# A change to a kernel

A Trainium2 kernel in Tile. Each change is traced through the code before it is run; then its result is given, and at the end why.

## The inputs

From the reference program:

~~~python
D_MODEL = 2048
BATCH = 1
SEQ = 512
DEPTH = 1
DEC_BATCH = 1
DEC_SEQ = 64
PAST_LEN = 512
CHUNK = 64
N_HEADS = 8
HEAD_DIM = 128
ATTN_W = N_HEADS * HEAD_DIM
CONV_GROUPS = 8
CONV_CH = D_MODEL - ATTN_W
CONV_WIDTH = 3
IN_COLS = 3 * ATTN_W + 3 * CONV_CH
D_FF = ((8 * D_MODEL + 3 * 256 - 1) // (3 * 256)) * 256
QBLOCK = 128
EPS = 1e-6
kernel_name = "stick_breaking_shortconv_hybrid_stream_step"
_drawn_inputs = setup_inputs
def setup_inputs(seed: int = 0) -> dict:
    key = jax.random.key(seed)
    ks = jax.random.split(key, 20)
    f32 = jnp.float32
    nrm = lambda k, shape, s: jax.random.normal(k, shape, f32) * s
    return {
        "x_prompt": nrm(ks[0], (BATCH, SEQ, D_MODEL), 1.0),
        "x_sample": nrm(ks[1], (DEC_BATCH, DEC_SEQ, D_MODEL), 1.0),
        "cache_k": nrm(ks[2], (DEPTH, DEC_BATCH, PAST_LEN, N_HEADS, HEAD_DIM), 1.0),
        "cache_v": nrm(ks[3], (DEPTH, DEC_BATCH, PAST_LEN, N_HEADS, HEAD_DIM), 1.0),
        "state_conv": nrm(ks[4], (DEPTH, DEC_BATCH, CONV_WIDTH - 1, CONV_CH), 1.0),
        "g_norm1": 1.0 + nrm(ks[5], (DEPTH, D_MODEL), 0.01),
        "w_in": nrm(ks[6], (DEPTH, D_MODEL, IN_COLS), D_MODEL ** -0.5),
        "g_q": 1.0 + nrm(ks[7], (DEPTH, HEAD_DIM), 0.01),
        "g_k": 1.0 + nrm(ks[8], (DEPTH, HEAD_DIM), 0.01),
        "conv_w": nrm(ks[9], (DEPTH, CONV_WIDTH, CONV_CH), CONV_WIDTH ** -0.5),
        "g_attn_out": 1.0 + nrm(ks[10], (DEPTH, ATTN_W), 0.01),
        "g_conv_out": 1.0 + nrm(ks[11], (DEPTH, CONV_CH), 0.01),
        "w_out": nrm(ks[12], (DEPTH, D_MODEL, D_MODEL), D_MODEL ** -0.5),
        "g_norm2": 1.0 + nrm(ks[13], (DEPTH, D_MODEL), 0.01),
        "w_gate": nrm(ks[14], (DEPTH, D_MODEL, D_FF), D_MODEL ** -0.5),
        "w_up": nrm(ks[15], (DEPTH, D_MODEL, D_FF), D_MODEL ** -0.5),
        "w_down": nrm(ks[16], (DEPTH, D_FF, D_MODEL), D_FF ** -0.5),
    }
def setup_inputs(seed=0):
    import zlib
    import numpy as np
    out = dict(_drawn_inputs(seed))
    spreads = {}
    factors = {'g_norm1': 3.739,
     'g_q': 8.0,
     'g_k': 5.404,
     'g_attn_out': 47.129,
     'g_conv_out': 43.536,
     'g_norm2': 31.593,
     'state_conv': 3.977}
    for name, (base, spread) in spreads.items():
        noise = np.random.default_rng([zlib.crc32(name.encode()), seed]).standard_normal(out[name].shape)
        drawn = base * np.exp(spread * noise) if base else spread * noise
        out[name] = __import__('jax').numpy.asarray(drawn.astype(out[name].dtype))
    for name, factor in factors.items():
        out[name] = (out[name] * factor).astype(out[name].dtype)
    return out
~~~

## The kernel

This version passes the check below.

~~~python
import heapq
import math
from contextlib import ExitStack
import concourse.bass as bass
import concourse.tile as tile
from concourse import mybir
from concourse.masks import make_identity
from concourse._compat import with_exitstack
F32 = mybir.dt.float32
F32R = mybir.dt.float32r
AF = mybir.ActivationFunctionType
ALU = mybir.AluOpType
PSUM = bass.MemoryType.PSUM
P = 128
TP = 512
TS = 64
T = TP + TS
HALF = T // 2
HALVES = ((0, HALF), (HALF, T))
D = 2048
KD = D // P
NH = 8
AW = NH * P
NG = 8
CW = NG * P
FF = 5632
NFF = FF // P
CH = 4
EPS = 1e-6
NEG = -1.0e30
QB = TP // P
class Pipeline:
    def __init__(self):
        self.now, self.seq, self.heap = 0, 0, []
    def spawn(self, gen, delay=0):
        self.seq += 1
        heapq.heappush(self.heap, (self.now + delay, self.seq, gen))
    def run_due(self):
        while self.heap and self.heap[0][0] <= self.now:
            gen = heapq.heappop(self.heap)[2]
            try:
                self.spawn(gen, next(gen))
            except StopIteration:
                pass
    def tick(self):
        self.now += 1
        self.run_due()
    def flush(self):
        while self.heap:
            self.now = max(self.now, self.heap[0][0])
            self.run_due()
@with_exitstack
def tile_hybrid_stream_step(
    ctx: ExitStack,
    tc: tile.TileContext,
    x_prompt, x_sample, cache_k, cache_v, state_conv, g_norm1, w_in, g_q, g_k, conv_w,
    g_attn_out, g_conv_out, w_out, g_norm2, w_gate, w_up, w_down,
    y_prompt, y_sample, k_prompt, v_prompt, conv_prompt, k_sample, v_sample, conv_sample,
):
    nc = tc.nc
    mm = nc.tensor.matmul
    xp, xs = x_prompt[0], x_sample[0]
    ck, cv = cache_k[0, 0], cache_v[0, 0]
    w_in, w_out, w_gate, w_up, w_down = w_in[0], w_out[0], w_gate[0], w_up[0], w_down[0]
    yp, ys = y_prompt[0], y_sample[0]
    kp, vp, ks, vs = k_prompt[0, 0], v_prompt[0, 0], k_sample[0, 0], v_sample[0, 0]
    ctx.enter_context(tc.manual_schedule(engines={mybir.EngineType.PE}))
    nc.scalar.preload_act_table_set("natural_log_exp_and_others")
    const = ctx.enter_context(tc.tile_pool(name="const", bufs=1, side="left"))
    wpool = ctx.enter_context(tc.tile_pool(name="wpool", bufs=2, side="left"))
    rpool = ctx.enter_context(tc.tile_pool(name="rpool", bufs=1, side="left"))
    tmp = ctx.enter_context(tc.tile_pool(name="tmp", bufs=2, side="left"))
    xt_dram = tc.dram_tile([KD, P, T], F32, name="xt_dram")
    ps_pj = ctx.enter_context(tc.tile_pool(name="ps_pj", bufs=3, space=PSUM))
    specs = []
    def col_chunk(w, col):
        specs.append((w[:, col : col + P].rearrange("(k p) c -> p k c", p=P), KD, P))
    for h in range(NH):
        for j in range(3):
            col_chunk(w_in, j * AW + h * P)
    for g in range(NG):
        for j in (1, 2, 0):
            col_chunk(w_in, 3 * AW + j * CW + g * P)
    for half in range(2):
        for c in range(D // 256):
            specs.append((w_out[half * AW : (half + 1) * AW, c * 256 : (c + 1) * 256]
                          .rearrange("(k p) c -> p k c", p=P), NH, 256))
    def down_specs(c):
        for d in range(D // 512):
            specs.append((w_down[c * CH * P : (c + 1) * CH * P, d * 512 : (d + 1) * 512]
                          .rearrange("(k p) c -> p k c", p=P), CH, 512))
    NCHK = NFF // CH
    ff_order = []
    for c in range(NCHK):
        for j in range(CH):
            ff_order.append(("gu", c * CH + j))
            if j == 0 and c > 0:
                ff_order.append(("down", c - 1))
    ff_order.append(("down", NCHK - 1))
    for kind, i in ff_order:
        if kind == "gu":
            col_chunk(w_gate, i * P)
            col_chunk(w_up, i * P)
        else:
            down_specs(i)
    ready = []
    def weight_tiles(i):
        src, nk, ncol = specs[i]
        raw = wpool.tile([P, 2048], F32, tag="raw", name=f"raw{i}")
        hi = wpool.tile([P, 2048], F32R, tag="whi", name=f"whi{i}")
        lo = wpool.tile([P, 2048], F32R, tag="wlo", name=f"wlo{i}")
        ready.append((hi.rearrange("p (k c) -> p k c", k=nk), lo.rearrange("p (k c) -> p k c", k=nk)))
        return raw, hi, lo, raw.rearrange("p (k c) -> p k c", k=nk), src
    def weight_parts(raw, hi, lo, a, b, lo_eng):
        nc.scalar.copy(out=hi[:, a:b], in_=raw[:, a:b])
        lo_eng.tensor_tensor(out=lo[:, a:b], in0=raw[:, a:b], in1=hi[:, a:b].bitcast(F32), op=ALU.subtract)
    def emit_weight(i):
        raw, hi, lo, raw3, src = weight_tiles(i)
        nc.sync.dma_start(out=raw3, in_=src)
        for a in (0, 1024):
            weight_parts(raw, hi, lo, a, a + 1024, nc.vector)
    pos = [0]
    def next_weight():
        i = pos[0]
        pos[0] += 1
        while len(ready) < min(i + 2, len(specs)):
            emit_weight(len(ready))
        out = ready[i]
        ready[i] = None
        return out
    pipe = Pipeline()
    def step(ps, whi, wlo, csl, xhi, xlo, k, nk, a, b):
        for n, (w_, x_) in enumerate(((whi, xhi), (wlo, xhi), (whi, xlo))):
            mm(ps, w_[:, k, csl], x_[:, k, a:b], start=(k == 0 and n == 0), stop=(k == nk - 1 and n == 2))
    def product(ps, whi, wlo, csl, xhi, xlo, nk, a, b):
        for k in range(nk):
            step(ps, whi, wlo, csl, xhi, xlo, k, nk, a, b)
            pipe.tick()
    def split(hi, lo, src, lo_eng=None):
        nc.scalar.copy(out=hi, in_=src)
        (lo_eng or nc.vector).tensor_tensor(out=lo, in0=src, in1=hi.bitcast(F32), op=ALU.subtract)
    ident = const.tile([P, P], F32, name="ident")
    make_identity(nc, ident)
    onef = const.tile([P, P], F32, name="onef")
    nc.vector.memset(onef, 1.0)
    oner = const.tile([P, P], F32R, name="oner")
    nc.vector.tensor_copy(oner, onef)
    neg1r = const.tile([P, P], F32R, name="neg1r")
    nc.vector.tensor_scalar(out=neg1r, in0=onef, scalar1=-1.0, scalar2=None, op0=ALU.mult)
    neg1f = const.tile([P, P], F32, name="neg1f")
    nc.vector.memset(neg1f, -1.0)
    trif = const.tile([P, P], F32, name="trif")
    nc.gpsimd.affine_select(out=trif, in_=neg1f, compare_op=ALU.is_ge, fill=0.0, base=0,
                            pattern=[[-1, P]], channel_multiplier=1)
    trir = const.tile([P, P], F32R, name="trir")
    nc.vector.tensor_copy(trir, trif)
    m01 = const.tile([P, P], F32, name="m01")
    nc.gpsimd.affine_select(out=m01, in_=onef, compare_op=ALU.is_ge, fill=0.0, base=-1,
                            pattern=[[1, P]], channel_multiplier=-1)
    mneg = const.tile([P, P], F32, name="mneg")
    nc.vector.tensor_scalar(out=mneg, in0=m01, scalar1=-NEG, scalar2=NEG, op0=ALU.mult, op1=ALU.add)
    s01 = const.tile([P, TS], F32, name="s01")
    nc.gpsimd.affine_select(out=s01, in_=onef[:, :TS], compare_op=ALU.is_ge, fill=0.0, base=TS - 1,
                            pattern=[[1, TS]], channel_multiplier=-1)
    nc.gpsimd.memset(s01[:TS, :], 0.0)
    sneg = const.tile([P, TS], F32, name="sneg")
    nc.vector.tensor_scalar(out=sneg, in0=s01, scalar1=-NEG, scalar2=NEG, op0=ALU.mult, op1=ALU.add)
    ps_z = tc.alloc_tile_pool(name="ps_z", bufs=1, space=PSUM)
    def misc(name):
        return ps_z.tile([P, 512], F32, tag="misc", name=name, bufs=2)
    rows = {}
    def load_vectors():
        r0 = 0
        for name, ap, n in (("gq", g_q[0], 1), ("gk", g_k[0], 1),
                            ("ga", g_attn_out[0], NH), ("gc", g_conv_out[0], NG),
                            ("cw", conv_w[0].rearrange("w d -> (w d)"), 3 * NG),
                            ("st", state_conv[0, 0].rearrange("w d -> (w d)"), 2 * NG), ("g2", g_norm2[0], KD)):
            rows[name] = r0
            nc.sync.dma_start(out=vraw[r0 : r0 + n, :], in_=ap.rearrange("(r c) -> r c", c=P))
            r0 += n
    g1c = const.tile([P, KD], F32, name="g1c")
    vec = const.tile([P, P], F32, name="vec")
    gqs = const.tile([P, 1], F32, name="gqs")
    def turn_vectors():
        ps = misc("ps_vec")
        nc.tensor.transpose(ps[:, :P], vraw, ident)
        nc.vector.tensor_copy(vec, ps[:, :P])
        nc.vector.tensor_scalar(out=gqs, in0=vec[:, rows["gq"] : rows["gq"] + 1], scalar1=1.0 / math.sqrt(P),
                                scalar2=None, op0=ALU.mult)
    epst = const.tile([P, 5], F32, name="epst")
    nc.vector.memset(epst, EPS)
    nhalf = const.tile([P, 5], F32, name="nhalf")
    nc.vector.memset(nhalf, -0.5)
    def col(name, i=0):
        return vec[:, rows[name] + i : rows[name] + i + 1]
    xpool = tc.alloc_tile_pool(name="xpool", bufs=1, side="right")
    xhi = xpool.tile([P, KD, T], F32R, name="xhi")
    xlo = xpool.tile([P, KD, T], F32R, name="xlo")
    apool = tc.alloc_tile_pool(name="apool", bufs=1, side="left")
    o_attn = apool.tile([P, NH, T], F32, name="o_attn")
    hpool = tc.alloc_tile_pool(name="hpool", bufs=1, side="left")
    vraw = hpool.tile([P, P], F32, name="vraw")
    nc.vector.memset(vraw, 0.0)
    g1raw = hpool.tile([KD, P], F32, name="g1raw")
    R1 = rpool.tile([P, T], F32, tag="R", name="R1", bufs=2)
    XCH = ((0, 1), (1, 2), (2, 4), (4, 6), (6, 8), (8, 12), (12, 16))
    SCH = ((0, 4), (4, 8), (8, 16))
    ssx = rpool.tile([P, 5, len(XCH)], F32, name="ssx")
    nc.vector.memset(ssx, 1.0)
    nc.vector.memset(ssx[:, 4, :], 0.0)
    nc.vector.memset(ssx[TS:, 4, :], 1.0)
    xin, xsn = {}, {}
    def load_x(c):
        k0, k1 = XCH[c]
        xin[c] = hpool.tile([P, 4, (k1 - k0) * P], F32, name=f"xin{c}")
        nc.sync.dma_start(out=xin[c], in_=xp[:, k0 * P : k1 * P].rearrange("(i p) c -> p i c", p=P))
    def load_s(c):
        k0, k1 = SCH[c]
        xsn[c] = hpool.tile([TS, (k1 - k0) * P], F32, name=f"xsn{c}")
        nc.sync.dma_start(out=xsn[c], in_=xs[:, k0 * P : k1 * P])
    def turn_samples(c):
        k0, k1 = SCH[c]
        pss = misc(f"psx_s{c}")
        for k in range(k1 - k0):
            nc.tensor.transpose(pss[:, k * TS : (k + 1) * TS], xsn[c][:, k * P : (k + 1) * P], ident[:TS, :TS])
        return pss
    def turn_x(kt, c, k, sc, pss):
        psx = ps_z.tile([P, 512], F32, tag=f"z{kt % 3}", name=f"psx{kt}")
        for i in range(4):
            nc.tensor.transpose(psx[:, i * P : (i + 1) * P], xin[c][:, i, k * P : (k + 1) * P], ident)
        if kt < NH:
            st = o_attn[:, kt, :]
        elif kt < KD - 1:
            st = hpool.tile([P, T], F32, tag="st", name=f"st{kt}", bufs=7)
        else:
            st = rpool.tile([P, T], F32, tag="R", name=f"st{kt}", bufs=2)
        nc.scalar.copy(out=st[:, :TP], in_=psx)
        ks_ = kt - SCH[sc][0]
        nc.scalar.copy(out=st[:, TP:], in_=pss[:, ks_ * TS : (ks_ + 1) * TS])
        stores.append((kt, st))
        nc.vector.tensor_scalar(out=xhi[:, kt, :], in0=st, scalar1=g1c[:, kt : kt + 1], scalar2=None, op0=ALU.mult)
        nc.vector.scalar_tensor_tensor(out=xlo[:, kt, :], in0=st, scalar=g1c[:, kt : kt + 1],
                                       in1=xhi[:, kt, :].bitcast(F32), op0=ALU.mult, op1=ALU.subtract)
    squares = [(c, i) for c in range(len(XCH)) for i in range(4)] + [(c, 4) for c in range(len(SCH))]
    def square(c, i):
        src = xin[c][:, i, :] if i < 4 else xsn[c]
        r = src.shape[0]
        nc.scalar.activation(out=src, in_=src, func=AF.Square, accum_out=ssx[:r, i, c : c + 1])
    LAG = 3
    stores = []
    with tc.manual_schedule(engines={mybir.EngineType.Activation, mybir.EngineType.DVE, mybir.EngineType.SP}):
        raw, hi, lo, raw3, src = weight_tiles(0)
        w0h, w0l = ready[0]
        def load_w0(q):
            nc.sync.dma_start(out=raw3[:, 4 * q : 4 * q + 4, :], in_=src[:, 4 * q : 4 * q + 4, :])
        load_x(0)
        load_s(0)
        nc.sync.dma_start(out=g1raw, in_=g_norm1[0].rearrange("(r c) -> r c", c=P))
        load_x(1)
        load_w0(0)
        load_x(2)
        load_x(3)
        load_s(1)
        load_w0(1)
        load_x(4)
        load_s(2)
        load_x(5)
        load_w0(2)
        load_x(6)
        load_w0(3)
        w1 = weight_tiles(1)
        nc.sync.dma_start(out=w1[3], in_=w1[4])
        q0ps = [ps_pj.tile([P, HALF], F32, tag="pj", name="pj") for _ in HALVES]
        for kt in range(KD + LAG):
            if kt == 14:
                load_vectors()
            if kt == KD - 1:
                for kt_, st in stores:
                    nc.sync.dma_start(out=xt_dram[kt_], in_=st)
                stores.clear()
            for sc, (k0, k1) in enumerate(SCH):
                if kt == k0:
                    pss, psc = turn_samples(sc), sc
            if kt == 0:
                psg = misc("ps_g1")
                nc.tensor.transpose(psg[:, :KD], g1raw, ident[:KD, :KD])
                nc.vector.tensor_copy(out=g1c, in_=psg[:, :KD])
            for c, (k0, k1) in enumerate(XCH):
                if k0 <= kt < k1:
                    turn_x(kt, c, kt - k0, psc, pss)
            if kt in (0, 4, 8, 12):
                weight_parts(raw, hi, lo, kt * P, (kt + 4) * P, nc.gpsimd)
            if kt in (15, 16):
                weight_parts(*w1[:3], (kt - 15) * 1024, (kt - 14) * 1024, nc.gpsimd)
            if kt >= 4 and squares and XCH[squares[0][0]][1] <= kt:
                square(*squares.pop(0))
            if kt >= LAG:
                for ps, (a, b) in zip(q0ps, HALVES):
                    step(ps, w0h, w0l, slice(0, P), xhi, xlo, kt - LAG, KD, a, b)
        pos[0] = 1
        while squares:
            square(*squares.pop(0))
        nc.sync.dma_start(out=xt_dram[KD - 1], in_=stores[0][1])
        turn_vectors()
        ssr = rpool.tile([P, 5], F32, name="ssr")
        nc.vector.reduce_sum(out=ssr, in_=ssx, axis=mybir.AxisListType.X)
        nc.vector.tensor_scalar(out=ssr, in0=ssr, scalar1=1.0 / D, scalar2=EPS, op0=ALU.mult, op1=ALU.add)
        rst = rpool.tile([P, 5], F32, name="rst")
        nc.gpsimd.tensor_tensor(out=rst, in0=ssr, in1=nhalf, op=ALU.pow)
    def row_scale():
        psr = misc("ps_r1")
        psr2 = misc("ps_r1s")
        for i in range(5):
            n = P if i < 4 else TS
            dst = psr[:, i * P : (i + 1) * P] if i < 4 else psr2[:, :TS]
            mm(dst, onef[:n, :], dg[:n, i, :n], start=True, stop=True)
        nc.vector.tensor_copy(R1[:, :TP], psr)
        nc.vector.tensor_copy(R1[:, TP:], psr2[:, :TS])
    hpool.release()
    def rsqrt_mean(dst, src, n, width):
        ms = tmp.tile([P, HALF], F32, tag="ms", name="ms", bufs=1)[:, :width]
        y = tmp.tile([P, HALF], F32, tag="y", name="y")[:, :width]
        t = tmp.tile([P, HALF], F32, tag="t", name="t", bufs=1)[:, :width]
        nc.vector.tensor_scalar(out=ms, in0=src, scalar1=1.0 / n, scalar2=EPS, op0=ALU.mult, op1=ALU.add)
        nc.scalar.activation(out=y, in_=ms, func=AF.Ln)
        nc.scalar.activation(out=y, in_=y, func=AF.Exp, scale=-0.5)
        nc.vector.tensor_tensor(out=t, in0=y, in1=y, op=ALU.mult)
        nc.vector.scalar_tensor_tensor(out=t, in0=t, scalar=-0.5, in1=ms, op0=ALU.mult, op1=ALU.mult)
        nc.vector.scalar_tensor_tensor(out=dst, in0=t, scalar=1.5, in1=y, op0=ALU.add, op1=ALU.mult)
    def channel_sums(src_hi, src_lo, a, b, name):
        ps = misc(name)[:, : b - a]
        mm(ps, oner, src_hi, start=True, stop=False)
        mm(ps, oner, src_lo, start=False, stop=True)
        return ps
    UW = T + 4
    cpool = tc.alloc_tile_pool(name="cpool", bufs=1, side="left")
    t1 = tc.alloc_tile_pool(name="t1", bufs=1, side="left")
    dg = t1.tile([P, 5, P], F32, tag="vtok", name="dg")
    for i in range(5):
        n = P if i < 4 else TS
        nc.vector.tensor_scalar(out=dg[:n, i, :n], in0=ident[:n, :n], scalar1=rst[:n, i : i + 1], scalar2=None,
                                op0=ALU.mult)
    def project(evac, banks=(None, None), defer=None):
        whi, wlo = next_weight()
        for bank, (a, b) in zip(banks, HALVES):
            if bank:
                ps = ps_z.tile([P, 512], F32, tag=bank, name="pjz")[:, :HALF]
            else:
                ps = ps_pj.tile([P, HALF], F32, tag="pj", name="pj")
            product(ps, whi, wlo, slice(0, P), xhi, xlo, KD, a, b)
            if defer is None:
                evac(ps, a, b)
            else:
                defer.append((evac, ps, a, b))
    lags = [0]
    def norm_evac(name, gcol, dst_f, dst_hi, dst_lo, first, after=None):
        E = t1.tile([P, T], F32, tag="E", name=f"E{name}", bufs=2)
        def rest(a, b, sh, sl):
            if first:
                lags[0] += 5
            yield 12 + lags[0] if first else 12
            ss = channel_sums(sh, sl, a, b, "ss")
            r = tmp.tile([P, HALF], F32, tag="r", name="r")
            rsqrt_mean(r, ss, P, HALF)
            nc.vector.scalar_tensor_tensor(out=dst_f[:, a:b], in0=E[:, a:b], scalar=gcol, in1=r,
                                           op0=ALU.mult, op1=ALU.mult)
            e = min(b, TP)
            split(dst_hi[:, a:e], dst_lo[:, a:e], dst_f[:, a:e])
            if after and b == T:
                pipe.spawn(after)
        def evac(ps, a, b):
            nc.vector.tensor_tensor(out=E[:, a:b], in0=ps, in1=R1[:, a:b], op=ALU.mult)
            sq = tmp.tile([P, HALF], F32, tag="sq", name="sq")
            sh = tmp.tile([P, HALF], F32R, tag="sh", name="sh")
            sl = tmp.tile([P, HALF], F32R, tag="sl", name="sl")
            nc.scalar.activation(out=sq, in_=E[:, a:b], func=AF.Square)
            split(sh, sl, sq)
            pipe.spawn(rest(a, b, sh, sl))
        return evac
    def to_tokens(src, name, dst):
        pa = misc(f"{name}a")
        for i in range(4):
            nc.tensor.transpose(pa[:, i * P : (i + 1) * P], src[:, i * P : (i + 1) * P], ident)
        nc.vector.tensor_copy(out=dst[:, 0:4, :].rearrange("p i c -> p (i c)"), in_=pa)
        yield 8
        pb = misc(f"{name}b")
        nc.tensor.transpose(pb[:, :P], src[:, T - P : T], ident)
        nc.scalar.copy(out=dst[:, 4, :], in_=pb[:, :P])
    def softplus(dst, ps, scratch):
        nc.scalar.activation(out=scratch, in_=ps, func=AF.Abs)
        nc.scalar.activation(out=scratch, in_=scratch, func=AF.Exp, scale=-1.0)
        nc.scalar.activation(out=scratch, in_=scratch, func=AF.Ln, bias=1.0)
        nc.vector.scalar_tensor_tensor(out=dst, in0=ps, scalar=0.0, in1=scratch, op0=ALU.max, op1=ALU.add)
    kw = dict(start=False, skip_group_check=True)
    def attend(h, st):
        qf, qh, ql, kf, kh, kl, kcT, cV = (st[n] for n in ("qf", "qh", "ql", "kf", "kh", "kl", "kcT", "cV"))
        yield 15
        z = [ps_z.tile([P, 512], F32, tag=f"z{i}", name=f"z{i}") for i in range(3)]
        zb = [z[0], z[1][:, :384], z[2][:, :256], z[2][:, 256:384]]
        pr = [t1.tile([P, (T, 384, 384)[i]], F32, tag=f"pr{i}", name=f"pr{i}") for i in range(3)]
        pb = [pr[0][:, :512], pr[1], pr[2][:, :256], pr[2][:, 256:384]]
        ph = [t1.tile([P, (T, 384, 256)[i]], F32R, tag=f"ph{i}", name=f"ph{i}") for i in range(3)]
        pl = [t1.tile([P, (T, 384, 256)[i]], F32R, tag=f"pl{i}", name=f"pl{i}") for i in range(3)]
        width = (512, 384, 256)
        full = (512, 384, 384)
        def scores(i):
            kk, q0 = slice(i * P, (i + 1) * P), i * P
            if i == 3:
                mm(zb[i], kf[:, kk], qf[:, q0:TP], stop=False, **kw)
                return
            for n, (a_, b_) in enumerate(((kh, qh), (kl, qh), (kh, ql))):
                mm(zb[i], a_[:, kk], b_[:, q0:TP], start=(n == 0), stop=False, skip_group_check=True)
        for b in (2, 1, 0):
            parts = (2, 3) if b == 2 else (b,)
            w = full[b]
            for i in parts:
                scores(i)
            softplus(pr[b][:, :w], z[b][:, :w], pr[b][:, :w])
            for i in parts:
                nc.gpsimd.tensor_tensor(out=pb[i][:, :P], in0=pb[i][:, :P], in1=m01, op=ALU.mult)
            split(ph[b][:, : width[b]], pl[b][:, : width[b]], pr[b][:, : width[b]])
            if b == 2:
                nc.gpsimd.tensor_tensor(out=pb[2][:, P:], in0=pb[2][:, P:], in1=pb[3], op=ALU.add)
                s1h = t1.tile([P, 256], F32R, tag="s1h", name="s1h")
                s1l = t1.tile([P, 256], F32R, tag="s1l", name="s1l")
                split(s1h, s1l, pb[2])
            if b == 1:
                nc.gpsimd.tensor_tensor(out=pb[1][:, P:], in0=pb[1][:, P:], in1=pb[2], op=ALU.add)
                s0h = t1.tile([P, 384], F32R, tag="s0h", name="s0h")
                s0l = t1.tile([P, 384], F32R, tag="s0l", name="s0l")
                split(s0h, s0l, pb[1])
        zs = misc("zs")
        for b in (4, 3, 2, 1, 0):
            lk = kf[:, T - P : T] if b == 4 else kcT[:, b * P : (b + 1) * P]
            mm(zs[:, b * TS : b * TS + P], lk, qf[:, T - P : T], start=True, stop=True, skip_group_check=True)
        zc = t1.tile([P, 320], F32, tag="zc", name="zc")
        nc.scalar.copy(out=zc, in_=zs[:, TS : TS + 320])
        yield 2
        ktok = t1.tile([P, 5, P], F32, tag="ktok", name="ktok")
        yield from to_tokens(kf, "kt", ktok)
        nc.sync.dma_start(out=kp[:, h, :].rearrange("(i p) d -> p i d", p=P), in_=ktok[:, 0:4, :])
        nc.sync.dma_start(out=ks[:, h, :], in_=ktok[TS:, 4, :])
        def weights(b):
            for i in ((2, 3) if b == 2 else (b,)):
                nc.vector.scalar_tensor_tensor(out=zb[i][:, :P], in0=zb[i][:, :P], scalar=0.0, in1=mneg,
                                               op0=ALU.min, op1=ALU.add)
            nc.scalar.activation(out=pr[b][:, : full[b]], in_=z[b][:, : full[b]], func=AF.Exp)
            split(ph[b][:, : width[b]], pl[b][:, : width[b]], pr[b][:, : width[b]])
        yield 18
        mm(zb[3], trif, pb[3], stop=False, **kw)
        mm(zb[2][:, P:], neg1f, pb[3], stop=False, **kw)
        mm(zb[2], trir, ph[2], stop=False, **kw)
        mm(zb[2], trir, pl[2], stop=True, **kw)
        weights(2)
        yield 5
        mm(zb[1], trir, ph[1], stop=False, **kw)
        mm(zb[1], trir, pl[1], stop=False, **kw)
        mm(zb[1][:, P:], neg1r, s1h, stop=False, **kw)
        mm(zb[1][:, P:], neg1r, s1l, stop=True, **kw)
        weights(1)
        yield 5
        mm(zb[0], trir, ph[0][:, :TP], stop=False, **kw)
        mm(zb[0], trir, pl[0][:, :TP], stop=False, **kw)
        mm(zb[0][:, P:], neg1r, s0h, stop=False, **kw)
        mm(zb[0][:, P:], neg1r, s0l, stop=True, **kw)
        weights(0)
        yield 16
        vtok, vh, vl = st["vtok"], st["vh"], st["vl"]
        po = misc("po")
        mm(po[:, 384:512], vtok[:, 3, :], pb[3], start=True, stop=False, skip_group_check=True)
        for i in (2, 1, 0):
            for n, (a_, b_) in enumerate(((vh, ph[i]), (vl, ph[i]), (vh, pl[i]))):
                mm(po[:, i * P : 512], a_[:, i, :], b_[:, : 512 - i * P], stop=(i == 0 and n == 2), **kw)
        nc.scalar.copy(out=o_attn[:, h, :TP], in_=po)
        sp = t1.tile([P, T], F32, tag="pr0", name="sp")
        softplus(sp[:, :320], zc, sp[:, :320])
        nc.gpsimd.tensor_tensor(out=sp[:, 256:320], in0=sp[:, 256:320], in1=s01, op=ALU.mult)
        sh = t1.tile([P, T], F32R, tag="ph0", name="sph")
        sl = t1.tile([P, T], F32R, tag="pl0", name="spl")
        sums = sp[:, 320:]
        nc.gpsimd.tensor_copy(sums[:, 192:256], sp[:, 256:320])
        for b in (2, 1, 0):
            nc.gpsimd.tensor_tensor(out=sums[:, b * TS : (b + 1) * TS], in0=sums[:, (b + 1) * TS : (b + 2) * TS],
                                    in1=sp[:, (b + 1) * TS : (b + 2) * TS], op=ALU.add)
        split(sh, sl, sp)
        yield 18
        cz = misc("cz")
        mm(cz[:, :320], trir, sh[:, :320], start=True, stop=False, skip_group_check=True)
        mm(cz[:, :320], trir, sl[:, :320], stop=False, **kw)
        mm(cz[:, :256], neg1r, sh[:, 320:], stop=False, **kw)
        mm(cz[:, :256], neg1r, sl[:, 320:], stop=True, **kw)
        ws = t1.tile([P, 384], F32, tag="pr1", name="ws")
        nc.gpsimd.memset(ws[:, :TS], 0.0)
        nc.vector.tensor_tensor(out=ws[:, TS:], in0=cz[:, :320], in1=zc, op=ALU.add)
        nc.vector.scalar_tensor_tensor(out=ws[:, 320:], in0=ws[:, 320:], scalar=0.0, in1=sneg,
                                       op0=ALU.min, op1=ALU.add)
        nc.scalar.activation(out=ws[:, TS:], in_=ws[:, TS:], func=AF.Exp)
        yield 16
        os_ = misc("os")
        for b in range(5):
            lv = vtok[:, 4, :] if b == 4 else cV[:, b, :]
            mm(os_[:, :P], lv, ws[:, b * TS : b * TS + P], start=(b == 0), stop=(b == 4))
        nc.scalar.copy(out=o_attn[:, h, TP:], in_=os_[:, TS:P])
    def values(h, st, Ev):
        yield 5
        vtok = t1.tile([P, 5, P], F32, tag="vtok", name="vtok")
        yield from to_tokens(Ev, "vt", vtok)
        nc.sync.dma_start(out=vp[:, h, :].rearrange("(i p) d -> p i d", p=P), in_=vtok[:, 0:4, :])
        nc.sync.dma_start(out=vs[:, h, :], in_=vtok[TS:, 4, :])
        vh = t1.tile([P, 3, P], F32R, tag="vh", name="vh")
        vl = t1.tile([P, 3, P], F32R, tag="vl", name="vl")
        split(vh, vl, vtok[:, 0:3, :])
        st.update(vtok=vtok, vh=vh, vl=vl)
    def keys_cached(st):
        yield 20
        kc = misc("kc")
        for i in range(4):
            nc.tensor.transpose(kc[:, i * P : (i + 1) * P], st["cK"][:, i, :], ident)
        st["kcT"] = t1.tile([P, TP], F32, tag="kcT", name="kcT")
        nc.scalar.copy(out=st["kcT"], in_=kc)
    def head(h):
        st = {}
        st["cK"] = t1.tile([P, 4, P], F32, tag="cK", name="cK")
        st["cV"] = t1.tile([P, 4, P], F32, tag="cV", name="cV", bufs=2)
        nc.sync.dma_start(out=st["cK"], in_=ck[:, h, :].rearrange("(i p) d -> p i d", p=P))
        nc.sync.dma_start(out=st["cV"], in_=cv[:, h, :].rearrange("(i p) d -> p i d", p=P))
        for n in ("q", "k"):
            st[n + "f"] = t1.tile([P, T], F32, tag=n + "f", name=n + "f")
            st[n + "h"] = t1.tile([P, TP], F32R, tag=n + "h", name=n + "h")
            st[n + "l"] = t1.tile([P, TP], F32R, tag=n + "l", name=n + "l")
        q_evac = norm_evac("q", gqs, st["qf"], st["qh"], st["ql"], h == 0)
        k_evac = norm_evac("k", col("gk"), st["kf"], st["kh"], st["kl"], h == 0, after=attend(h, st))
        pipe.spawn(keys_cached(st))
        if h == 0:
            waiting = [(q_evac, ps, a, b) for ps, (a, b) in zip(q0ps, HALVES)]
            project(k_evac, (None, "z1"), waiting)
            row_scale()
            for evac, ps, a, b in waiting:
                evac(ps, a, b)
        else:
            project(q_evac)
            project(k_evac)
        Ev = t1.tile([P, T], F32, tag="E", name="Ev", bufs=2)
        def v_evac(ps, a, b):
            nc.vector.tensor_tensor(out=Ev[:, a:b], in0=ps, in1=R1[:, a:b], op=ALU.mult)
        project(v_evac, ("z2", None) if h == 0 else (None, None))
        pipe.spawn(values(h, st, Ev))
    for h in range(NH):
        head(h)
    cstate = rpool.tile([P, 2, 2, NG], F32, name="cstate")
    bt = {}
    def open_b():
        pipe.flush()
        t1.release()
        bt["pool"] = bpool = tc.alloc_tile_pool(name="bpool", bufs=1, side="left")
        bt["oc"] = bpool.tile([P, NG, T], F32, name="o_conv")
        bt["ah"] = bpool.tile([P, NH, T], F32R, name="mixa_hi")
        bt["al"] = bpool.tile([P, NH, T], F32R, name="mixa_lo")
    def make_mix(src, gname, hi, lo, rows_of):
        R = rpool.tile([P, T], F32, tag="R", name=f"R{gname}", bufs=2)
        for a, b in HALVES:
            acc = tmp.tile([P, HALF], F32, tag="acc", name="acc", bufs=1)
            for i in range(8):
                sq = acc if i == 0 else tmp.tile([P, HALF], F32, tag="sq", name="sqg")
                nc.scalar.activation(out=sq, in_=src[:, i, a:b], func=AF.Square)
                if i:
                    nc.gpsimd.tensor_tensor(out=acc, in0=acc, in1=sq, op=ALU.add)
            sh = tmp.tile([P, HALF], F32R, tag="sh", name="shg")
            sl = tmp.tile([P, HALF], F32R, tag="sl", name="slg")
            split(sh, sl, acc)
            yield rows_of
            ss = channel_sums(sh, sl, a, b, "ssg")
            rsqrt_mean(R[:, a:b], ss, 8 * P, HALF)
        for i in range(8):
            for a, b in HALVES:
                m = tmp.tile([P, HALF], F32, tag="r", name="m")
                nc.vector.scalar_tensor_tensor(out=m, in0=src[:, i, a:b], scalar=col(gname, i), in1=R[:, a:b],
                                               op0=ALU.mult, op1=ALU.mult)
                split(hi[:, i, a:b], lo[:, i, a:b], m)
            yield 2
    def conv_group(g):
        gates = []
        def evac_gc(ps, a, b):
            t = tmp.tile([P, HALF], F32, tag="sq", name="gcr")
            nc.vector.tensor_tensor(out=t, in0=ps, in1=R1[:, a:b], op=ALU.mult)
            nc.vector.tensor_tensor(out=t, in0=t, in1=R1[:, a:b], op=ALU.mult)
            gates.append(t)
        project(evac_gc)
        u = cpool.tile([P, UW], F32, tag="u", name="u")
        c = cpool.tile([P, UW - 2], F32, tag="c", name="c")
        nc.gpsimd.memset(u[:, 0:2], 0.0)
        for r in range(2):
            nc.gpsimd.tensor_copy(u[:, TP + 2 + r : TP + 3 + r], col("st", r * NG + g))
        def evac_hc(ps, a, b):
            t = gates[0] if a == 0 else gates[1]
            e = min(b, TP)
            nc.vector.tensor_tensor(out=u[:, a + 2 : e + 2], in0=ps[:, : e - a], in1=t[:, : e - a], op=ALU.mult)
            if b > TP:
                nc.vector.tensor_tensor(out=u[:, TP + 4 :], in0=ps[:, e - a :], in1=t[:, e - a :], op=ALU.mult)
        project(evac_hc)
        nc.gpsimd.tensor_copy(cstate[:, 0, :, g], u[:, TP : TP + 2])
        nc.gpsimd.tensor_copy(cstate[:, 1, :, g], u[:, UW - 2 : UW])
        nc.scalar.activation(out=c, in_=u[:, 0 : UW - 2], func=AF.Copy, scale=col("cw", g))
        for r in (1, 2):
            nc.vector.scalar_tensor_tensor(out=c, in0=u[:, r : UW - 2 + r], scalar=col("cw", r * NG + g), in1=c,
                                           op0=ALU.mult, op1=ALU.add)
        def evac_gb(ps, a, b):
            if not bt:
                open_b()
            o_conv = bt["oc"]
            t = tmp.tile([P, HALF], F32, tag="y", name="gbr")
            nc.vector.tensor_tensor(out=t, in0=ps, in1=R1[:, a:b], op=ALU.mult)
            e = min(b, TP)
            nc.vector.tensor_tensor(out=o_conv[:, g, a:e], in0=t[:, : e - a], in1=c[:, a:e], op=ALU.mult)
            if b > TP:
                nc.vector.tensor_tensor(out=o_conv[:, g, TP:], in0=t[:, e - a :], in1=c[:, TP + 2 :], op=ALU.mult)
        project(evac_gb)
    for g in range(NG):
        conv_group(g)
        if g == 1:
            pipe.spawn(make_mix(o_attn, "ga", bt["ah"], bt["al"], 30))
    pipe.flush()
    def state_out():
        yield 6
        pst = misc("ps_state")
        nc.tensor.transpose(pst[:32, :P], cstate.rearrange("p a r g -> p (a r g)"), ident)
        cst = rpool.tile([32, P], F32, name="cst")
        nc.scalar.copy(out=cst, in_=pst[:32, :P])
        nc.sync.dma_start(out=conv_prompt[0, 0].rearrange("r (g c) -> (r g) c", c=P), in_=cst[:16, :])
        nc.sync.dma_start(out=conv_sample[0, 0].rearrange("r (g c) -> (r g) c", c=P), in_=cst[16:, :])
    xpool.release()
    ypool = tc.alloc_tile_pool(name="ypool", bufs=1, side="right")
    x2 = ypool.tile([P, KD, T], F32, name="x2")
    mpool = tc.alloc_tile_pool(name="mpool", bufs=1, side="right")
    mixc_hi = mpool.tile([P, NG, T], F32R, name="mixc_hi")
    mixc_lo = mpool.tile([P, NG, T], F32R, name="mixc_lo")
    for kt in range(KD):
        nc.sync.dma_start(out=x2[:, kt, :], in_=xt_dram[kt])
    def out_proj(mhi, mlo, after=None):
        for c in range(D // 256):
            whi, wlo = next_weight()
            for j in range(2):
                kt = 2 * c + j
                for a, b in HALVES:
                    ps = ps_pj.tile([P, HALF], F32, tag="pj", name="pjo")
                    product(ps, whi, wlo, slice(j * P, (j + 1) * P), mhi, mlo, 8, a, b)
                    nc.vector.tensor_tensor(out=x2[:, kt, a:b], in0=ps, in1=x2[:, kt, a:b], op=ALU.add)
                if after:
                    after(kt)
    pipe.spawn(state_out())
    pipe.spawn(make_mix(bt["oc"], "gc", mixc_hi, mixc_lo, 40))
    out_proj(bt["ah"], bt["al"])
    pipe.flush()
    bt["pool"].release()
    cpool.release()
    apool.release()
    h2pool = tc.alloc_tile_pool(name="h2pool", bufs=1, side="left")
    h2hi = h2pool.tile([P, KD, T], F32R, name="h2hi")
    h2lo = h2pool.tile([P, KD, T], F32R, name="h2lo")
    acc2 = [h2pool.tile([P, HALF], F32, name=f"acc2_{i}") for i in range(2)]
    def after_b2(kt):
        nc.scalar.activation(out=h2hi[:, kt, :], in_=x2[:, kt, :], func=AF.Copy, scale=col("g2", kt))
        nc.vector.scalar_tensor_tensor(out=h2lo[:, kt, :], in0=x2[:, kt, :], scalar=col("g2", kt),
                                       in1=h2hi[:, kt, :].bitcast(F32), op0=ALU.mult, op1=ALU.subtract)
        for i, (a, b) in enumerate(HALVES):
            if kt == 0:
                nc.scalar.activation(out=acc2[i], in_=x2[:, kt, a:b], func=AF.Square)
            else:
                sq = tmp.tile([P, HALF], F32, tag="sq", name="sq2")
                nc.scalar.activation(out=sq, in_=x2[:, kt, a:b], func=AF.Square)
                nc.gpsimd.tensor_tensor(out=acc2[i], in0=acc2[i], in1=sq, op=ALU.add)
    out_proj(mixc_hi, mixc_lo, after_b2)
    R2 = rpool.tile([P, T], F32, tag="R", name="R2", bufs=2)
    parts2 = []
    for i in range(2):
        sh = tmp.tile([P, HALF], F32R, tag="sh", name="sh2")
        sl = tmp.tile([P, HALF], F32R, tag="sl", name="sl2")
        split(sh, sl, acc2[i])
        parts2.append((sh, sl))
    def row_scale2():
        for i, (a, b) in enumerate(HALVES):
            ss = channel_sums(*parts2[i], a, b, "ss2")
            rsqrt_mean(R2[:, a:b], ss, D, HALF)
    mpool.release()
    fpool = tc.alloc_tile_pool(name="fpool", bufs=1, side="right")
    turn = [0]
    def ps_tile(name):
        turn[0] += 1
        if turn[0] % 2:
            return ps_pj.tile([P, HALF], F32, tag="pj", name=name)
        return ps_z.tile([P, 512], F32, tag=f"z{turn[0] // 2 % 3}", name=name)[:, :HALF]
    hts = {}
    def gate_up(ft):
        hh = fpool.tile([P, T], F32R, tag="hh", name=f"hh{ft}", bufs=6)
        hl = fpool.tile([P, T], F32R, tag="hl", name=f"hl{ft}", bufs=6)
        hts[ft] = (hh, hl)
        ss = []
        def gate_evac(ps, a, b):
            gt = tmp.tile([P, HALF], F32, tag="y", name="gt")
            s = tmp.tile([P, HALF], F32, tag="r", name="s")
            nc.vector.tensor_tensor(out=gt, in0=ps, in1=R2[:, a:b], op=ALU.mult)
            nc.scalar.activation(out=s, in_=gt, func=AF.Silu)
            ss.append(s)
        whi, wlo = next_weight()
        waiting = []
        for a, b in HALVES:
            ps = ps_tile("pg")
            product(ps, whi, wlo, slice(0, P), h2hi, h2lo, KD, a, b)
            waiting.append((ps, a, b))
            if ft == 0 and a == 0:
                continue
            if ft == 0:
                row_scale2()
            for args in waiting:
                gate_evac(*args)
            waiting = []
        whi, wlo = next_weight()
        for i, (a, b) in enumerate(HALVES):
            ps = ps_tile("pu")
            product(ps, whi, wlo, slice(0, P), h2hi, h2lo, KD, a, b)
            ut = tmp.tile([P, HALF], F32, tag="sq", name="ut")
            nc.vector.tensor_tensor(out=ut, in0=ps, in1=R2[:, a:b], op=ALU.mult)
            nc.vector.tensor_tensor(out=ut, in0=ut, in1=ss[i], op=ALU.mult)
            split(hh[:, a:b], hl[:, a:b], ut)
    obs = {}
    def store_y(kt, half):
        c, j = kt // 2, kt % 2
        js = slice(j * P, (j + 1) * P)
        alone = c == KD // 2 - 1
        cs = slice(kt * P, (kt + 1) * P) if alone else slice(c * 256, (c + 1) * 256)
        if half == 0 and j == 0:
            obs["p"] = fpool.tile([P, 4, 256], F32, tag="ob", name="ob", bufs=2)
            obs["s"] = fpool.tile([TS, 256], F32, tag="obs", name="obs", bufs=2)
        ob, os_ = obs["p"], obs["s"]
        yield 5
        po = misc("pot")
        for i in (0, 1):
            nc.tensor.transpose(po[:, i * P : (i + 1) * P], x2[:, kt, (2 * half + i) * P : (2 * half + i + 1) * P], ident)
        if half:
            po2 = misc("pot2")
            nc.tensor.transpose(po2[:TS, :P], x2[:, kt, TP:], ident)
        nc.vector.tensor_copy(out=ob[:, 2 * half : 2 * half + 2, js],
                              in_=po[:, :256].rearrange("p (i c) -> p i c", i=2))
        sel = js if alone else slice(0, 256)
        if alone or j:
            nc.sync.dma_start(out=yp[2 * half * P : (2 * half + 2) * P, cs].rearrange("(i p) c -> p i c", p=P),
                              in_=ob[:, 2 * half : 2 * half + 2, sel])
        if half:
            nc.scalar.copy(out=os_[:, js], in_=po2[:TS, :P])
            if alone or j:
                nc.scalar.dma_start(out=ys[:, cs], in_=os_[:, sel])
    def down(c):
        last = c == NCHK - 1
        for d in range(D // 512):
            whi, wlo = next_weight()
            pss = {}
            def part(j, i, f):
                kt = 4 * d + j
                cs = slice(j * P, (j + 1) * P)
                a, b = HALVES[i]
                if f == 0:
                    pss[j, i] = ps_tile("pd")
                hh, hl = hts[c * CH + f]
                for n, (w_, x_) in enumerate(((whi, hh), (wlo, hh), (whi, hl))):
                    mm(pss[j, i], w_[:, f, cs], x_[:, a:b], start=(f == 0 and n == 0), stop=(f == CH - 1 and n == 2))
                pipe.tick()
                if f == CH - 1:
                    nc.vector.tensor_tensor(out=x2[:, kt, a:b], in0=pss[j, i], in1=x2[:, kt, a:b], op=ALU.add)
                    if last:
                        pipe.spawn(store_y(kt, i))
            if d == 0:
                order = [(j, i, f) for f in range(CH) for j in (0, 1) for i in (0, 1)]
                order += [(j, i, f) for j in (2, 3) for i in (0, 1) for f in range(CH)]
            else:
                order = [(j, i, f) for j in range(4) for i in (0, 1) for f in range(CH)]
            for args in order:
                part(*args)
    for kind, i in ff_order:
        if kind == "gu":
            gate_up(i)
        else:
            down(i)
    pipe.flush()
    ps_z.release()
    fpool.release()
    ypool.release()
    h2pool.release()
_INS = ["x_prompt", "x_sample", "cache_k", "cache_v", "state_conv", "g_norm1", "w_in", "g_q", "g_k", "conv_w",
        "g_attn_out", "g_conv_out", "w_out", "g_norm2", "w_gate", "w_up", "w_down"]
_OUTS = [((1, 512, 2048), "float32"), ((1, 64, 2048), "float32"),
         ((1, 1, 512, 8, 128), "float32"), ((1, 1, 512, 8, 128), "float32"), ((1, 1, 2, 1024), "float32"),
         ((1, 1, 64, 8, 128), "float32"), ((1, 1, 64, 8, 128), "float32"), ((1, 1, 2, 1024), "float32")]
def kernel(**inputs):
    import numpy as _np
    import concourse.bacc as _bacc
    import concourse.tile as _tile
    from concourse import mybir as _mybir
    from concourse.bass_utils import run_bass_kernel_spmd as _run
    nc = _bacc.Bacc("TRN2", target_bir_lowering=False, num_devices=1, dynamic_dma_scratch_size=1024)
    arrays, args = {}, []
    for name in _INS:
        a = _np.ascontiguousarray(inputs[name])
        arrays[f"in_{name}_dram"] = a
        args.append(nc.dram_tensor(f"in_{name}_dram", a.shape, _mybir.dt.from_np(a.dtype), kind="ExternalInput").ap())
    for i, (shape, dtype) in enumerate(_OUTS):
        dt = _mybir.dt.from_np(_np.dtype(dtype))
        args.append(nc.dram_tensor(f"out_{i}_dram", shape, dt, kind="ExternalOutput").ap())
    with _tile.TileContext(nc) as tc:
        tile_hybrid_stream_step(tc, *args)
    r = _run(nc, [arrays], core_ids=[0])
    return tuple(r.results[0][f"out_{i}_dram"] for i in range(len(_OUTS)))
~~~

## The check

Each version is built for the chip and then run in the instruction-level simulator with its race detector on. The run must end, and the outputs must be finite and agree with the reference within bounds. A version can fail by a data race, a semaphore race, a deadlock, NaN or inf, wrong values, a read of memory that it has not written, or a refusal by the build. The simulator fills memory that was never written with NaN and refuses most reads of bytes that still belong to an earlier tile. Tile gives a tile its slot at its first write; tiles of one tag take their slots in the order in which the code first writes them, while other ready work may be reordered; a deadlock over slots is found when the kernel is built. The race detector takes semaphore waits and drains, with what follows from them, as order. Queue order serves between TensorE's matmuls and transposes, except in the row-tile case below; on another engine it does not order a compute instruction's write after an earlier compute instruction's read, whatever the distance. It also counts as data races, when nothing orders them, two engines on one PSUM bank and 32-partition quadrant, reads included; two matmuls from different row tiles of one tiling mode into one bank and quadrant; and two Pool instructions in which different Q7 cores both read or both write the same 16 partitions, the cores being counted from each operand's start partition. A wait on an engine's compute instruction covers its earlier compute instructions. Most reads of SBUF or PSUM bytes last written under another tensor's name are refused, padding included.

## Change 1, to the kernel above

~~~diff
--- before.py
+++ after.py
@@ -104,18 +104,22 @@
         else:
             down_specs(i)
     ready = []
-    def weight_tiles(i):
+    def weight_raw(i):
         src, nk, ncol = specs[i]
         raw = wpool.tile([P, 2048], F32, tag="raw", name=f"raw{i}")
+        return raw, raw.rearrange("p (k c) -> p k c", k=nk), src
+    def weight_split(i):
+        nk = specs[i][1]
         hi = wpool.tile([P, 2048], F32R, tag="whi", name=f"whi{i}")
         lo = wpool.tile([P, 2048], F32R, tag="wlo", name=f"wlo{i}")
         ready.append((hi.rearrange("p (k c) -> p k c", k=nk), lo.rearrange("p (k c) -> p k c", k=nk)))
-        return raw, hi, lo, raw.rearrange("p (k c) -> p k c", k=nk), src
+        return hi, lo
     def weight_parts(raw, hi, lo, a, b, lo_eng):
         nc.scalar.copy(out=hi[:, a:b], in_=raw[:, a:b])
         lo_eng.tensor_tensor(out=lo[:, a:b], in0=raw[:, a:b], in1=hi[:, a:b].bitcast(F32), op=ALU.subtract)
     def emit_weight(i):
-        raw, hi, lo, raw3, src = weight_tiles(i)
+        raw, raw3, src = weight_raw(i)
+        hi, lo = weight_split(i)
         nc.sync.dma_start(out=raw3, in_=src)
         for a in (0, 1024):
             weight_parts(raw, hi, lo, a, a + 1024, nc.vector)
@@ -249,7 +253,8 @@
     LAG = 3
     stores = []
     with tc.manual_schedule(engines={mybir.EngineType.Activation, mybir.EngineType.DVE, mybir.EngineType.SP}):
-        raw, hi, lo, raw3, src = weight_tiles(0)
+        raw, raw3, src = weight_raw(0)
+        hi, lo = weight_split(0)
         w0h, w0l = ready[0]
         def load_w0(q):
             nc.sync.dma_start(out=raw3[:, 4 * q : 4 * q + 4, :], in_=src[:, 4 * q : 4 * q + 4, :])
@@ -268,13 +273,16 @@
         load_w0(2)
         load_x(6)
         load_w0(3)
-        w1 = weight_tiles(1)
-        nc.sync.dma_start(out=w1[3], in_=w1[4])
+        raw1, raw1v, src1 = weight_raw(1)
+        hi1, lo1 = weight_split(1)
+        nc.sync.dma_start(out=raw1v, in_=src1)
         q0ps = [ps_pj.tile([P, HALF], F32, tag="pj", name="pj") for _ in HALVES]
         for kt in range(KD + LAG):
             if kt == 14:
                 load_vectors()
             if kt == KD - 1:
+                raw2, raw2v, src2 = weight_raw(2)
+                nc.sync.dma_start(out=raw2v, in_=src2)
                 for kt_, st in stores:
                     nc.sync.dma_start(out=xt_dram[kt_], in_=st)
                 stores.clear()
@@ -291,7 +299,7 @@
             if kt in (0, 4, 8, 12):
                 weight_parts(raw, hi, lo, kt * P, (kt + 4) * P, nc.gpsimd)
             if kt in (15, 16):
-                weight_parts(*w1[:3], (kt - 15) * 1024, (kt - 14) * 1024, nc.gpsimd)
+                weight_parts(raw1, hi1, lo1, (kt - 15) * 1024, (kt - 14) * 1024, nc.gpsimd)
             if kt >= 4 and squares and XCH[squares[0][0]][1] <= kt:
                 square(*squares.pop(0))
             if kt >= LAG:
@@ -307,6 +315,9 @@
         nc.vector.tensor_scalar(out=ssr, in0=ssr, scalar1=1.0 / D, scalar2=EPS, op0=ALU.mult, op1=ALU.add)
         rst = rpool.tile([P, 5], F32, name="rst")
         nc.gpsimd.tensor_tensor(out=rst, in0=ssr, in1=nhalf, op=ALU.pow)
+    hi2, lo2 = weight_split(2)
+    for a in (0, 1024):
+        weight_parts(raw2, hi2, lo2, a, a + 1024, nc.vector)
     def row_scale():
         psr = misc("ps_r1")
         psr2 = misc("ps_r1s")
@@ -358,7 +369,7 @@
         def rest(a, b, sh, sl):
             if first:
                 lags[0] += 5
-            yield 12 + lags[0] if first else 12
+            yield 12 + lags[0] if first else 13
             ss = channel_sums(sh, sl, a, b, "ss")
             r = tmp.tile([P, HALF], F32, tag="r", name="r")
             rsqrt_mean(r, ss, P, HALF)
@@ -394,7 +405,7 @@
     kw = dict(start=False, skip_group_check=True)
     def attend(h, st):
         qf, qh, ql, kf, kh, kl, kcT, cV = (st[n] for n in ("qf", "qh", "ql", "kf", "kh", "kl", "kcT", "cV"))
-        yield 15
+        yield 15 + (10 if h == 0 else 0)
         z = [ps_z.tile([P, 512], F32, tag=f"z{i}", name=f"z{i}") for i in range(3)]
         zb = [z[0], z[1][:, :384], z[2][:, :256], z[2][:, 256:384]]
         pr = [t1.tile([P, (T, 384, 384)[i]], F32, tag=f"pr{i}", name=f"pr{i}") for i in range(3)]
~~~

### Trace

1. Hunks in order.
   - `weight_tiles` is split into `weight_raw` (tag `raw`) and `weight_split` (tags `whi`, `wlo`, append to `ready`).
   - `emit_weight`, weight 0 and weight 1 use the two halves.
   - At `kt == KD - 1` a DMA into `raw2` is placed on SP ahead of the `xt_dram` stores.
   - `weight_parts` for weight 1 gets renamed arguments.
   - After the manual block, `hi2`, `lo2` are made and written by ScalarE and VectorE.
   - In `rest`, the later heads' delay goes from 12 to 13.
   - `attend` waits 25 ticks instead of 15 for head 0. Among its tiles' tags are `z0..z2`, `pr0..pr2`, `ph*`, `pl*`, `zc` and `misc`.

2. Does `raw2` overwrite weight 0 too early? Tag `raw` has two slots, so `raw2` takes `raw0`'s. The last reads of `raw0` are `weight_parts(raw, hi, lo, kt * P, (kt + 4) * P, nc.gpsimd)` at kt=12, traced before kt=15. They need `load_w0(3)`, which is earlier on SP. The SP wait points only backwards, so neither a race nor a cycle arises.

3. Who writes `raw2`, `hi2` and `lo2` before they are read? The DMA fills all 2048 columns, the loop `for a in (0, 1024)` writes both halves of `hi2` and `lo2`, and the `ready` views are over those tiles. `hi2` takes `hi0`'s slot, whose last reader is the `step` at kt=18 with k=15, already traced. `lo_eng` is `nc.vector` over SBUF, the same form as in `emit_weight`. The operands are legal.

4. Does the index in `next_weight` still match? `ready` has three entries on leaving the block. With pos=1 the loop asks for `len(ready) < 3` and emits nothing; with pos=2 it emits weight 3, which takes slot 1 from weight 1 after weight 1's products were traced. The columns remain in step with `specs`.

5. Tick count for head 0. The q product uses `step` without `pipe.tick()`, so head 0 starts at 0. The k project ends at 32. The four `rest` generators are spawned at 32 and first run at 33, yielding 17, 22, 27 and 32, so they resume at 50, 55, 60 and 65. The last one spawns `attend(0)`, which runs at 65 in the same `run_due`. It formerly resumed at 80, and now at 90. The v project ends at 64.

6. Tick count for head 1, which begins at 64. Its k project ends at 128; `rest` for the second half starts at 129 and resumes at 142. `attend` runs there, yields 15 and resumes at 157 (formerly 156). So the gap between the two attentions' starts falls from 76 to 67.

7. Offsets inside `attend` from start S: `yield 2`, the 8 inside `to_tokens`, `yield 18`, 5, 5, 16, 18 and 16. The segments stand at S, S+2, S+10, S+28, S+33, S+38, S+54, S+72 and S+88. For head 0 these are 90, 92, 100, 118, 123, 128, 144, 162 and 178. For head 1 they are 157, 159, 167, 185, 190, 195, 211, 229 and 245.

8. Does `keys_cached(1)`, at 85, now come before head 0's use of `kcT`? It does: `kcT(0)` is read by the `zs` matmuls at 90. The ScalarE copy to `kcT(1)` waits for them while `kc` holds one of two `misc` slots. `zs` at 90 takes the other slot, vacated by `vtb` of 78, so PE proceeds, the copy follows and `kc` is freed. That closes. `qf(1)` is first written at 94, after the `zs` read at 90, and `kf(1)` at 126 after `ktb` at 100; those close as well.

9. Is the order of first writes on tag `pr1` still workable? The tag has one slot (`t1`, bufs=1). In head 0, `pr1` is written from 90 and last read by the `split` in `weights(1)` at 123. The later user is `ws = t1.tile([P, 384], F32, tag="pr1", name="ws")`, first written by `nc.gpsimd.memset(ws[:, :TS], 0.0)` at S+72 = 162. Head 1's `pr1` is first written in the score segment by `softplus(pr[b][:, :w], ...)` with b=1, at 157. Formerly these were 152 for `ws` and 156 for head 1's `pr1`; now head 1's `pr1` comes first.

10. What releases head 1's `pr1`? Its last accessors are the `Exp` and `split` in `weights(1)`, at 190. That `Exp` reads z1 after `mm(zb[1], trir, ph[1], ...)` and its companions, which PE issues at 190. PE is under `manual_schedule`, so it keeps the code's order.

11. What does PE meet before 190? At 178 head 0 issues `mm(os_[:, :P], lv, ws[:, b * TS : b * TS + P], ...)`, reading `ws` of head 0. That `ws` waits for the slot of head 1's `pr1`; that slot waits for the z1 matmuls at 190; those stand behind the `os` matmuls at 178. The loop is closed: `ws(0)` → `pr1(1)` release → PE at 190 → PE at 178 → `ws(0)`.

12. Could free reordering on other engines break the loop? The memset of `ws` is on GpSimd and unconstrained, but first writes within a tag keep code order and the tag has one slot. The PE part is fixed. Nothing else can free the slot.

13. Related place, tag `misc`: `zs(1)` at 157 is emptied into `zc(1)`, whose single slot is `zc(0)`, last read when `ws(0)` is formed and clamped. `cz(0)` at 162 is likewise emptied by writing `ws(0)`. Both `misc` slots therefore jam, and `values(1)` at 166 already finds none on PE. This second symptom has the same root.

14. The tags `pr0` and `ph0` fare better: `sp` and `sph` are first written at 144, before 157, and head 1's tiles wait on the `cz` matmuls at 162, which do not need them. No inversion there.

15. Weighing: the weight prefetch closes in every respect, and the one-tick change in `rest` is harmless alone. The ten extra ticks on head 0's `attend` put its S+72 segment behind the start of head 1's `attend` (162 against 157), inverting the single `pr1` slot's order against the fixed PE order. That cycle is independent of timing, and the build's slot allocation should meet it before any value is computed. The forecast is a deadlock.

Verdict before the run: it deadlocks (chance of passing: 4 in 100).

### Result

The version deadlocked.

~~~text
DeadlockException: Deadlock detected!
Tile u_5614 (needed by I-5616, InstMemset from kernel.py::602) is waiting for a slot of tag 'u' (without tag= or offset=, a tile's tag is its name) of pool 'cpool' (bufs=1); all of that tag's slots are held by u_5212.
Tile cV_1505 (needed by I-1507, InstDMACopy from kernel.py::537) is waiting for a slot of tag 'cV' (without tag= or offset=, a tile's tag is its name) of pool 't1' (bufs=2); all of that tag's slots are held by cV_536, cV_847.
Tile cK_2111 (needed by I-2113, InstDMACopy from kernel.py::536) is waiting for a slot of tag 'cK' (without tag= or offset=, a tile's tag is its name) of pool 't1' (bufs=1); all of that tag's slots are held by cK_1504.
Tile ws_1536 (needed by I-1537, InstMemset from kernel.py::504) is waiting for a slot of tag 'pr1' of pool 't1' (bufs=1); all of that tag's slots are held by pr1_1429.
Tile zc_1485 (needed by I-1486, InstTensorCopy from kernel.py::448) is waiting for a slot of tag 'zc' (without tag= or offset=, a tile's tag is its name) of pool 't1' (bufs=1); all of that tag's slots are held by zc_1052.
Tile vta_1554 (needed by I-1555, InstMatmult from kernel.py::394) is waiting for a slot of tag 'misc' of pool 'ps_z' (bufs=2); all of that tag's slots are held by cz_1531, zs_1479.
Tile whi8_1715 (needed by I-1718, InstTensorCopy from kernel.py::118) is waiting for a slot of tag 'whi' of pool 'wpool' (bufs=2); all of that tag's slots are held by whi6_1286, whi7_1517.
Tile raw10_2123 (needed by I-2126, InstDMACopy from kernel.py::123) is waiting for a slot of tag 'raw' of pool 'wpool' (bufs=2); all of that tag's slots are held by raw8_1714, raw9_1901.
If the tiles on a line above must be live at the same time, raise bufs= for their tag or give some of them another tag.
  line 819, in kernel: with _tile.TileContext(nc) as tc:
~~~

## Trying a fix

Steps 9 to 11 found this: `ws_1536` waits on tag `pr1`, held by `pr1_1429`; `zc_1485` and `vta_1554`, with `cz_1531` and `zs_1479` holding `misc`, follow. A repair must put head 0's S+72 before 157 while retaining some extra delay.

~~~diff
--- before.py
+++ after.py
@@ -406,5 +406,5 @@
     def attend(h, st):
         qf, qh, ql, kf, kh, kl, kcT, cV = (st[n] for n in ("qf", "qh", "ql", "kf", "kh", "kl", "kcT", "cV"))
-        yield 15 + (10 if h == 0 else 0)
+        yield 15 + (3 if h == 0 else 0)
         z = [ps_z.tile([P, 512], F32, tag=f"z{i}", name=f"z{i}") for i in range(3)]
         zb = [z[0], z[1][:, :384], z[2][:, :256], z[2][:, 256:384]]
~~~

Head 0's attention starts at 83, so `ws` comes at 155 and takes `pr1` before head 1's scores at 157. The `os` matmuls at 171 precede `vtb` at 174; `vta` at 166 holds one `misc` slot while `ktb` at 167 can drain the other. The prefetch and the 13 in `rest` stay. The remaining risk is an unseen tie among the close `misc` users, or a fault in the prefetch hidden until now; both look small. Chance of passing: 89 in 100.

The patched version passed the check.

The run confirms that the order of 155 before 157 builds and passes; it was not run on a chip. The patch cures the fault and gives up seven of the ten extra ticks. "A repair must put head 0's S+72 before 157" is too strong: the message also offers more `bufs=` for the tag or another tag. By the counts, a second slot or another tag for `pr1` alone would not do here. The copies of `vta` at 166 and `vtb` at 174 need the single `vtok` slot, which head 0's `os` matmuls still read at 178, and those matmuls need one of the two `misc` slots that `vta` and `vtb` then hold. The patch closes this too, with `os` at 171 before `vtb` at 174. The margin is two ticks. The prefetch and the 13 in `rest` passed together with it.

## Why change 1 failed

The rule is that first writes of one tag keep code order, and it comes from the check's text; with one slot, the earlier user must be able to finish on a TensorE held to code order by `manual_schedule`. Before the change the order was protected by four ticks: `ws` came at 152 and head 1's `pr1` at 156.

On a chip. The build stops while the instructions are being ordered, so no program exists and nothing reaches a chip.

The trace in hindsight. Step 9 decided it, on the counts of steps 5 to 7: 162 against 157, which recount correctly. Steps 10 to 13 carry it to the cycle. The message bears out step 13's jam of both `misc` slots, and that stop at 166 comes before the matmuls at 178 that step 11 uses. The trace does not count the second inversion, `os` at 178 after `vtb` at 174 on `vtok` and `misc`. Step 13 is loose on `zc(0)`: of the two instructions that form and clamp `ws(0)`, only the `tensor_tensor` reads it.

Step 14 is false in part: "head 1's tiles wait on the `cz` matmuls at 162" holds for `ph0` and `pl0`. The `pr0` tile waits for the reads of `sp` in the 144 segment, the last being `split(sh, sl, sp)`, and no matmul reads it. Step 4 is off in one detail: `weight_split(2)` stands after the manual block, so `ready` has two entries on leaving the block and three by the first `next_weight`; its conclusion stands.

The patched version keeps the weight 2 prefetch that steps 2 to 4 closed, so those doubts are settled for the check.

To carry over. When a delay in a tick-driven pipeline changes, recount for two neighbouring heads the tick of every first write on each tag whose slots they share, and of the last uses that free those slots. Compare both with TensorE's fixed order: here `pr1`, used for the scores and later for `ws`, and also `vtok` with `misc`.
